# A change to a kernel

A Trainium2 kernel in raw Bass. Each change is traced through the code before it is run; then its result is given, and at the end why.

## The inputs

From the reference program:

~~~python
D_MODEL = 2048
BATCH = 1
SEQ = 512
DEPTH = 2
DEC_BATCH = 8
DEC_SEQ = 8
PAST_LEN = 2048
PAGE_SIZE = 128
D_A = D_MODEL // 2
HD_A = 64
N_Q_A = D_A // HD_A
N_KV_A = 4
GROUP_A = N_Q_A // N_KV_A
WINDOW = 128
D_B = D_MODEL // 2
DK_B = 128
DV_B = 128
H_B = D_B // DV_B
D_QKV_B = 2 * H_B * DK_B + H_B * DV_B
DN_CONV = 4
DN_CHUNK = 64
D_C = D_MODEL
CF_CONV = 31
N_EVEN = (DEPTH + 1) // 2
N_ODD = DEPTH // 2
D_IN_EVEN = N_Q_A * HD_A + 2 * N_KV_A * HD_A + D_A + D_QKV_B + 2 * H_B + D_B
D_IN_ODD = 3 * D_C
EPS = 1e-6
kernel_name = 'hybrid_swa_gdn_conformer_step'
_drawn_inputs = setup_inputs
def setup_inputs(seed: int = 0) -> dict:
    key = jax.random.key(seed)
    ks = jax.random.split(key, 24)
    f32 = jnp.float32
    def nrm(k, shape, scale):
        return jax.random.normal(k, shape, f32) * scale
    buf = min(WINDOW, PAST_LEN)
    dt = jnp.exp(jax.random.uniform(ks[12], (N_EVEN, H_B), f32, math.log(1e-3), math.log(1e-1)))
    return {
        'x_prompt': nrm(ks[0], (BATCH, SEQ, D_MODEL), 1.0),
        'x_sample': nrm(ks[1], (DEC_BATCH, DEC_SEQ, D_MODEL), 1.0),
        'cache_win_k': nrm(ks[2], (N_EVEN, DEC_BATCH, buf, N_KV_A, HD_A), 1.0),
        'cache_win_v': nrm(ks[3], (N_EVEN, DEC_BATCH, buf, N_KV_A, HD_A), 1.0),
        'state_dn': nrm(ks[4], (N_EVEN, DEC_BATCH, H_B, DK_B, DV_B), 0.1),
        'state_dn_conv': nrm(ks[5], (N_EVEN, DEC_BATCH, DN_CONV - 1, D_QKV_B), 1.0),
        'state_cf_conv': nrm(ks[6], (N_ODD, DEC_BATCH, CF_CONV - 1, D_C), 1.0),
        'norm_gain': 1.0 + nrm(ks[7], (DEPTH, D_MODEL), 0.02),
        'w_in_even': nrm(ks[8], (N_EVEN, D_MODEL, D_IN_EVEN), D_MODEL ** -0.5),
        'w_out_even': nrm(ks[9], (N_EVEN, D_A + D_B, D_MODEL), (D_A + D_B) ** -0.5),
        'attn_sinks': nrm(ks[10], (N_EVEN, N_Q_A), 0.5),
        'dn_conv_w': nrm(ks[11], (N_EVEN, DN_CONV, D_QKV_B), DN_CONV ** -0.5),
        'dn_a_log': jnp.log(jax.random.uniform(ks[13], (N_EVEN, H_B), f32, 1.0, 16.0)),
        'dn_dt_bias': dt + jnp.log(-jnp.expm1(-dt)),
        'dn_norm_gain': 1.0 + nrm(ks[14], (N_EVEN, DV_B), 0.02),
        'w_in_odd': nrm(ks[15], (N_ODD, D_MODEL, D_IN_ODD), D_MODEL ** -0.5),
        'w_out_odd': nrm(ks[16], (N_ODD, D_C, D_MODEL), D_C ** -0.5),
        'cf_conv_w': nrm(ks[17], (N_ODD, CF_CONV, D_C), CF_CONV ** -0.5),
        'cf_conv_b': nrm(ks[18], (N_ODD, D_C), 0.02),
        'cf_ln_gain': 1.0 + nrm(ks[19], (N_ODD, D_C), 0.02),
        'cf_ln_bias': nrm(ks[20], (N_ODD, D_C), 0.02),
        'final_norm_gain': 1.0 + nrm(ks[21], (D_MODEL,), 0.02),
    }
def setup_inputs(seed=0):
    import zlib
    import numpy as np
    out = dict(_drawn_inputs(seed))
    spreads = {}
    factors = {'attn_sinks': 32.622,
     'dn_norm_gain': 7.064,
     'cf_conv_b': 4.439,
     'cf_ln_gain': 31.198,
     'cf_ln_bias': 30.246,
     'final_norm_gain': 7.609}
    for name, (base, spread) in spreads.items():
        noise = np.random.default_rng([zlib.crc32(name.encode()), seed]).standard_normal(out[name].shape)
        drawn = base * np.exp(spread * noise) if base else spread * noise
        out[name] = jnp.asarray(drawn.astype(out[name].dtype))
    for name, factor in factors.items():
        out[name] = (out[name] * factor).astype(out[name].dtype)
    return out
~~~

## The kernel

This version passes the check below. Parts that the changes do not touch are left out, as marked.

~~~python
from contextlib import ExitStack
import numpy as np
import concourse.bass as bass
from concourse import mybir
F32 = mybir.dt.float32
F32R = mybir.dt.float32r
ALU = mybir.AluOpType
ACT = mybir.ActivationFunctionType
AX_X = mybir.AxisListType.X
P = 128
D = 2048
KT = D // P
NB, NT = 8, 8
SEQ = 512
NC = SEQ // P
# ... lines 16 to 19 left out
H = 8
W = 128
EPS = 1e-6
# ... lines 23 to 34 left out
C_ID, C_TRI, C_ONE = 0, 128, 256
C_NEG = C_CAU = 384
# ... lines 37 to 55 left out
class Steps:
    def __init__(self, sem, names):
        self.sem, self.names, self.index = sem, names, {n: i for i, n in enumerate(names)}
    def at(self, name, it=0):
        return it * len(self.names) + self.index[name] + 1
class Tally:
    def __init__(self, sem):
        self.sem, self.k = sem, 0
    def inc(self, ins):
        ins.then_inc(self.sem, 1)
        self.k += 1
# ... lines 67 to 85 stand in the diff
_groups = [["k_tok"], ["v_tok"], ["norm"], [], ["gram"], ["gcum"]] + [[]] * 7
SAMP_PLAN = [[(n, None) for n in g] for g in _groups] + [[] for _ in range(13, 48)]
for _g in range(H // 2):
    for _piece in range(4):
# ... lines 90 to 96 left out
SPE = counts([n if h is None else f"{n}{h}" for g in SAMP_PLAN for n, h in g])
SD = counts(["kg", "ssum", "vs", "dmask", "dmask2", "Mt", "Mtb", "attn", "mc", "solve", "Xt"]
            + [f"{s}{h}" for g in range(H // 2) for s, h in (("r", g), ("vp", g), ("o", g), ("S", 2 * g), ("S", 2 * g + 1))]
            + ["on"])
SA = counts(["sq", "decay"] + [f"{s}{g}" for g in range(H // 2) for s in ("ks", "q")] + ["osq"])
SP_ = counts(["gB", "nrm", "rn", "bn", "bp", "B"] + [f"vx{h}" for h in range(H)]
             + ["f1", "f2", "f3", "f4", "f5"])
SATT_PLAN = {1: "last_turn", 3: "last", 5: "scores", 11: "turn", 13: "turn_new", 16: "v_new0", 19: "weigh0", 22: "v_new1",
             25: "weigh1"}
# ... lines 106 to 114 stand in the diff
DVE_PLAN |= {31: ["on"]}
_at = {(n if h is None else f"{n}{h}"): i for i, g in enumerate(SAMP_PLAN) for n, h in g}
_at["low"] = _at["gcum"] + 3
_after = {"kg": "k_tok", "ssum": "norm", "vs": "v_tok", "dmask": "gcum", "dmask2": "gcum", "Mt": "gcum",
          "Mtb": "gcum", "attn": "gcum", "mc": "low", "solve": "low", "Xt": "low",
# ... lines 120 to 122 left out
_aact = {"sq": "k_tok", "decay": "gcum", "osq": f"o{H // 2 - 1}"}
# ... lines 124 to 131 left out
LN_SQ = {3: range(0, 6), 4: range(6, 12), 5: range(12, 16)}
LN_Y = {7: (0, 1), 8: (2, 3), 9: (4, 5), 10: (6, 7), 11: (8, 9)} | {k + 2: (k,) for k in range(10, 13)}
LN_Y |= {15: (13, 14)}
SAD = counts(["bias0", "bias1", "bias2", "max", "max2", "neg", "sub", "den", "inv", "prob", "turned_new",
# ... lines 136 to 142 stand in the diff
POOL_SUMS = POOL_TAPS - 1
assert POOL_TAPS % 3 == 0
ZRING = 7
LOW_LAG = (2, 12, 2, 2)
# ... lines 147 to 150 left out
NORM_START, NORM_VG, NORM_LN, NORM_END = 0, 2, 4, 5
# ... lines 152 to 156 left out
def split_order(turn):
    return [*range(6), *range(8, KT), 6, 7] if turn == 1 else list(range(KT))
def blk(c):
    return (c // 2) * HALF + (c % 2) * P
# ... lines 161 to 166 stand in the diff
        def sem(name):
            return ctx.enter_context(nc.semaphore(name))
        act_hi = sb("act_hi", [P, KT, TOK], F32R)
        act_lo = sb("act_lo", [P, KT, TOK], F32R)
# ... lines 171 to 176 left out
        small = sb("small", [P, 464])
        arena = sb("arena", [P, 12076])
        acc = ctx.enter_context(nc.psum_tensor("acc", [P, 2, 2, 512], F32))
        gp = ctx.enter_context(nc.psum_tensor("gp", [P, 4, 512], F32))
        ident, tri, ones = cst[:, C_ID:C_ID + P], cst[:, C_TRI:C_TRI + P], cst[:, C_ONE:C_ONE + P]
        negm, caus = cst[:, C_NEG:C_NEG + P], cst[:, C_CAU:C_CAU + 2 * P]
        cfw = par[:, P_CFW:P_CFW + KT * CF].rearrange("p (j t) -> p j t", t=CF)
        cfb = par[:, P_CFB:P_CFB + KT].unsqueeze(2)
# ... lines 185 to 188 left out
        def bank4(lo, n=1):
            return gp[:, lo:lo + n, :].rearrange("p b (c t) -> p (b c) t", t=P)
# ... lines 191 to 204 left out
        kqv = [kqv0, kqv1]
        kg = cut(SEQ).rearrange("p (c t) -> p c t", t=P)
        vs = cut(SEQ).rearrange("p (c t) -> p c t", t=P)
        attn = cut(SEQ).rearrange("p (c t) -> p c t", t=P)
# ... lines 209 to 214 left out
        samp = cut(H * 3 * NS).rearrange("p (h s t) -> p h s t", h=H, s=3)
        gates = cut(H * 35).rearrange("p (h k c) -> p h k c", h=H, k=7)
        KG, KNG, KEG, KNEG, KEK, KEL, KBETA = range(7)
        fa = full[:, 0:8, :].rearrange("p k t -> p (k t)")
# ... lines 219 to 231 stand in the diff
        cw = [small[:, 40:52], small[:, 52:64]]
        ssum, nrm, rn = small[:, 64:72], small[:, 72:80], small[:, 80:88]
        bp, bn = small[:, 88:92], small[:, 92:96]
        osum, f_a, f_b = small[:, 96:100], small[:, 100:104], small[:, 104:108]
# ... lines 236 to 241 left out
        def tiny(n):
            nonlocal cb
            cb += n
            assert cb <= 296
            return sm4[:, cb - n:cb]
        nmax, esum, esink, dsink = ([tiny(4), tiny(4)] for _ in range(4))
        amax, nmax_s, esum_s, amax_s, dsink_s = tiny(4), tiny(8), tiny(8), tiny(8), tiny(8)
        sos, ssum_s, nrm_s, rn_s = tiny(8), tiny(16)[0:NS], tiny(16)[0:NS], tiny(16)[0:NS]
        bn_s, bp_s, fa_s, fb_s = (tiny(8)[0:NS] for _ in range(4))
# ... lines 251 to 258 stand in the diff
        cst_in, par_in, prev_in = sem("cst_in"), sem("par_in"), sem("prev_in")
        raw_in = [sem("raw_in0"), sem("raw_in1")]
        whi_done, wlo_done = sem("whi_done"), sem("wlo_done")
        w_used = sem("w_used")
        acc_free = [sem("acc_free0"), sem("acc_free1")]
# ... lines 264 to 271 left out
        pe_h, dve_h = Steps(sem("pe_head"), PE_HEAD), Steps(sem("dve_head"), DVE_HEAD)
        act_h, pool_h = Steps(sem("act_head"), ACT_HEAD), Steps(sem("pool_head"), POOL_HEAD)
# ... lines 274 to 279 left out
        prep, prep_pe, prep_act = sem("prep"), sem("prep_pe"), sem("prep_act")
# ... lines 281 to 375 left out
        def per_row(ap, n):
            return ap.unsqueeze(2).to_broadcast([ap.shape[0], ap.shape[1], n])
        def per_group(ap, g):
            return ap.unsqueeze(1).to_broadcast([ap.shape[0], g, ap.shape[1]])
        @block.sync
        def _(sp):
# ... lines 382 to 401 left out
            def sampled_state(h):
                if h == 0:
                    sp.wait_ge(dve_h.sem, dve_h.at("y", H - 1))
                    sp.wait_ge(state_out, 16 * H)
                    sp.wait_ge(dnc_stored, 16)
                if h == 2:
                    sp.wait_ge(samp_dve, SD["Xt"])
# ... lines 409 to 458 left out
        def _(pe):
# ... lines 460 to 509 left out
            def spread_roots(norm, chunks=range(6)):
                pe.wait_ge(root_wide, norm + 1)
# ... lines 512 to 593 left out
            def gates_by_token():
                pe.wait_ge(ab_out, 1)
                pe.wait_ge(cst_in, 16)
                for c in range(NC):
                    pe.matmul(gp[:, 0, 16 * c:16 * c + 16], ab_t[:, c * P:(c + 1) * P], ab_sel, start=True, stop=True)
                pe.matmul(gp[0:NS, 0, 64:80], ab_t[:, SEQ:SEQ + NS], ab_sel, start=True, stop=True).then_inc(prep_pe, 1)
            def gate_sums():
                pe.wait_ge(prep, 2)
# ... lines 602 to 607 stand in the diff
                pe.matmul(gp[0:NS, 1, 72:80], cst[0:NS, C_ONES:C_ONES + NS], gks, start=True,
                          stop=True).then_inc(prep_pe, 1)
            def head_step(it, kb, name):
                kt, qt, vt = kqv[kb][:, 0, :], kqv[kb][:, 1, :], kqv[kb][:, 2, :]
                ck = lambda c: slice(c * P, (c + 1) * P)
                cd = lambda c: slice(c * HP2, (c + 1) * HP2)
                if name == "kv_tok":
                    pe.wait_ge(conv_silu, 3 * it + 3)
                    if not (isinstance(it, int) and it == 0):
                        pe.wait_ge(dve_h.sem, dve_h.at("y", it - 1))
                    else:
                        pe.wait_ge(prep, 4)
                    for c in range(NC):
# ... lines 621 to 634 stand in the diff
                        ins = pe.matmul(gp[:, 2 + c // 2, (c % 2) * 256:(c % 2) * 256 + 256], kt[:, ck(c)],
                                        kqv[kb][:, 0:2, ck(c)], start=True, stop=True)
                elif name[0] == "a":
                    l = int(name[1])
                    pe.wait_ge(pool_h.sem, pool_h.at(f"L{l}", it))
                    pe.wait_ge(dve_h.sem, dve_h.at("X" if l == FIRST else f"X{l - 1}", it))
                    for c in range(NC):
                        for h_ in diagonal if l < LEVELS - 1 else (upper,):
                            ins = pe.matmul(gp[h_, 1, cd(c)], mtl[l % 2][:, c, h_], x_d[:, c, :], start=True, stop=True)
                elif name[0] == "x":
                    l = int(name[1])
                    pe.wait_ge(act_h.sem, act_h.at(f"A{l}", it))
                    if l > FIRST:
                        pe.wait_ge(dve_h.sem, dve_h.at(f"T{l - 1}" if l - 1 in IN_BLOCKS else f"X{l - 1}", it))
                    if l < LEVELS - 1:
                        for c in range(NC):
# ... lines 651 to 654 left out
                        if l not in IN_BLOCKS:
                            for c in range(NC):
# ... lines 657 to 662 left out
                elif name == "o_chan":
                    pe.wait_ge(dve_h.sem, dve_h.at("on", it))
                    for c in range(NC):
                        ins = pe.transpose(gp[:, 0, ck(c)], on[:, c, :], ident)
                elif name[0:2] == "so":
                    c = int(name[2])
                    pe.wait_ge(dve_h.sem, dve_h.at(f"vp{c}", it))
                    pe.matmul(gp[:, 3, 0:P], kg[:, c, :], vp, start=True, stop=True)
                    ins = pe.matmul(gp[:, 0, 0:P], attn[:, c, :], vp, start=True, stop=True)
                elif name[0] == "s":
                    c = int(name[1])
                    pe.wait_ge(dve_h.sem, dve_h.at(f"o{c - 1}", it))
                    if c > 1:
                        pe.wait_ge(act_h.sem, act_h.at(f"q{c - 1}", it))
                    pe.matmul(gp[:, 0, 0:P], kt[:, ck(c)], st, start=True, stop=True)
                    ins = pe.matmul(gp[:, 1, 0:P], qt[:, ck(c)], st, start=True, stop=True)
                elif name[0] == "u":
                    c = int(name[1])
                    pe.wait_ge(dve_h.sem, dve_h.at(f"X{LEVELS - 1}" if c == 0 else f"r{c}", it))
                    ins = pe.matmul(gp[:, 2, 0:P], xt[:, c, :], vs[:, 0, :] if c == 0 else rr,
                                    start=True, stop=True)
                ins.then_inc(pe_h.sem, 1)
# ... lines 685 to 704 left out
            def samp_step(name, h=None):
                col = lambda h: slice((h % 4) * P, (h % 4 + 1) * P)
                sc = lambda h: slice(h * NS, (h + 1) * NS)
                if name == "k_tok":
                    pe.wait_ge(dve_h.sem, dve_h.at("y", H - 1))
# ... lines 710 to 712 left out
                elif name == "v_tok":
                    pe.wait_ge(samp_dve, SD["kg"])
                    for h in range(H):
                        ins = pe.transpose(gp[0:NS, 2 + h // 4, col(h)], samp[:, h, 2, :], ident)
                elif name == "norm":
                    pe.wait_ge(samp_act, SA["sq"])
# ... lines 719 to 722 left out
                elif name == "gram":
                    pe.wait_ge(samp_dve, SD["ssum"])
# ... lines 725 to 727 left out
                elif name == "gcum":
                    pe.wait_ge(samp_dve, SD["vs"])
                    pe.wait_ge(samp_pool, SP_["gB"])
# ... lines 731 to 733 left out
                elif name in ST_PIECES:
# ... lines 735 to 737 left out
                    if piece == 0:
                        pe.wait_ge(samp_dve, SD["dmask"] if g == 0 else SD[f"vp{g - 1}"])
# ... lines 740 to 745 left out
                elif name == "tr":
                    pe.wait_ge(samp_act, SA[f"ks{h}"])
                    pe.wait_ge(samp_dve, SD[f"S{2 * h - 1}"] if h else SD["attn"])
# ... lines 749 to 891 left out
            def out_section(n0, turn):
# ... lines 893 to 896 left out
                norm = NORM_VG if turn == 1 else NORM_END
# ... lines 898 to 934 left out
        def _(act):
            def copy(out, in_, scale=1.0):
                return act.activation(out, in_, ACT.Copy, scale=scale)
            def split_hi(m, s, half):
# ... lines 939 to 942 left out
                copy(w_hi[:, s, hs_], w_raw[:, half, :]).then_inc(whi_done, 1)
# ... lines 944 to 948 left out
            def act_split(turn, first=0, last=KT):
                for k in split_order(turn)[first:last]:
# ... lines 951 to 959 left out
                    copy(act_hi[:, k, :], full[:, k, :]).then_inc(ahi_done, 1)
            def half_split(turn, a, first, last):
                for k in range(first, last):
                    act.wait_ge(scaled, SCALED[turn] + KT * a + k + 1)
                    copy(act_hi[:, k, token_half(a)], full[:, k, token_half(a)]).then_inc(ahi_done, 1)
            def start_square(a, first, last):
                th = token_half(a)
                for k in range(first, last):
# ... lines 968 to 972 left out
                    act.activation(sqb4[k % 4][:, th], full[:, k, th], ACT.Square).then_inc(sq_done, 1)
# ... lines 974 to 985 left out
            copy(halves(ab_t[:, 0:SEQ]), gp[:, 2:4, 0:HP])
            copy(halves(ab_t[:, SEQ:TOK]), gp[:, 2:4, HP:HALF]).then_inc(ab_copied, 1)
            def head_act(it, kb, name):
                if name == "sq":
# ... lines 990 to 997 stand in the diff
                elif name[0] == "A":
                    l = int(name[1])
                    act.wait_ge(pe_h.sem, pe_h.at(f"a{l}", it))
                    a_ = gp[:, 1, 0:NC * HP2].rearrange("p (c t) -> p c t", t=HP2)
                    if l in IN_BLOCKS:
                        ins = copy(a1_d, a_)
                    elif l < LEVELS - 1:
                        for h_ in diagonal:
                            ins = copy(a1[h_, :, h_], a_[h_])
                    else:
                        ins = copy(a1_d[upper], a_[upper])
                elif name[0] == "q":
                    c = int(name[1])
                    act.wait_ge(pe_h.sem, pe_h.at(f"s{c}", it))
                    ins = copy(qs, gp[:, 1, 0:P], hs[:, KEG, c:c + 1])
                elif name == "osq":
                    act.wait_ge(dve_h.sem, dve_h.at("o3", it))
                    for c in range(NC):
                        ins = act.activation(o_sq[:, c, :], o_tok[:, c, :], ACT.Square, accum_out=osum[:, c:c + 1])
                ins.then_inc(act_h.sem, 1)
# ... lines 1018 to 1048 left out
            def evacuate_kv(j):
                tile_done((N_KV + j) // 2, (N_KV + j) % 2)
                if j == 0:
# ... lines 1052 to 1054 left out
                    act.wait_ge(pe_h.sem, pe_h.at("o_chan", H - 2))
                copy(halves(kv[:, j, :]), acc_of((N_KV + j) % 2)).then_inc(acc_free[(N_KV + j) % 2], 1)
            for ti in range(1, 4):
                for e in range(8):
                    next_split((1 + ti) // 2, (1 + ti) % 2, e)
                    if ti == 2 and e == 4:
                        act.wait_ge(prep, 1)
# ... lines 1062 to 1066 left out
                    if ti == 3 and e == 2:
                        act.wait_ge(prep, 3)
# ... lines 1069 to 1081 left out
            def query(j):
# ... lines 1083 to 1086 left out
                if j == 0:
                    act.wait_ge(dve_h.sem, dve_h.at("y", H - 1))
                copy(full[:, j, :].rearrange("p (a c) -> p a c", a=2), acc_of((N_Q + j) % 2)) \
                    .then_inc(acc_free[(N_Q + j) % 2], 1)
            def samp_act_step(name):
                if name == "sq":
                    act.wait_ge(samp_dve, SD["kg"])
# ... lines 1094 to 1107 left out
                elif name == "osq":
                    act.wait_ge(samp_dve, SD[f"o{H // 2 - 1}"])
                    act.wait_ge(samp_pe, SPE[f"o{H // 2 - 1}"])
                    for h in range(H):
                        ins = act.activation(osq_s[:, h, :], o_s[:, h, :], ACT.Square,
                                             accum_out=sos[:, h:h + 1])
                ins.then_inc(samp_act, 1)
            def att_exp(u):
# ... lines 1116 to 1119 left out
                for g in range(4):
                    act.activation(pr[:, g, lo:], pr[:, g, lo:], ACT.Exp, bias=nmax[u % 2][:, g:g + 1],
                                   accum_out=esum[u % 2][:, g:g + 1])
# ... lines 1123 to 1142 left out
            for t in range(16):
                n = N_Q + t
                for e in range(8):
# ... lines 1146 to 1149 left out
                    if slot == 1:
                        act.wait_ge(w_used, 2 * N_Q)
                        copy(halves(kv[:, 3, :]), acc_of(0)).then_inc(acc_free[0], 1)
# ... lines 1153 to 1169 left out
                    else:
                        for name in SATT_ACT.get(slot - SATT0, ()):
# ... lines 1172 to 1181 left out
                            elif name == "turned":
                                act.wait_ge(sa_pe, SAP["turn"])
                                copy(probT_s, bank4(0, 2)).then_inc(sa_act, 1)
# ... lines 1185 to 1198 left out
            def out_section(n0, turn):
                def post(j, jp, first=False):
# ... lines 1201 to 1204 left out
                    act.activation(sqb[jp], full[:, j, :], ACT.Square).then_inc(sq_done, 1)
# ... lines 1206 to 1224 left out
            def post_half(n0, turn, j, a):
# ... lines 1226 to 1231 left out
                act.activation(sqb[j % 2][:, th], full[:, j, th], ACT.Square).then_inc(sq_done, 1)
# ... lines 1233 to 1295 left out
            for t in range(KT + 1):
# ... lines 1297 to 1308 left out
                for k in LN_SQ.get(t, ()):
# ... lines 1310 to 1312 left out
                    act.activation(sqb[k % 2], full[:, k, :], ACT.Square).then_inc(ln_sq, 1)
# ... lines 1314 to 1330 left out
        def _(dve):
# ... lines 1332 to 1335 left out
            def tt(out, a, b, op):
                return dve.tensor_tensor(out, a, b, op)
            def stt(out, a, scalar, b, op0, op1):
                return dve.scalar_tensor_tensor(out=out, in0=a, scalar=scalar, in1=b, op0=op0, op1=op1)
            def ts(out, a, s0_, s1_=None, op0=ALU.mult, op1=None):
                if s1_ is None:
                    return dve.tensor_scalar(out, a, s0_, None, op0)
                return dve.tensor_scalar(out, a, s0_, s1_, op0, op1)
# ... lines 1344 to 1354 left out
            def token_norm(norm, sums):
                dve.wait_ge(norm_sum, sums)
                ts(ms6, gp[:, 3, 0:6], 1.0 / D, EPS, MUL, ADD).then_inc(var_ready, 1)
                dve.wait_ge(root, norm + 1)
                dve.tensor_copy(r6_wide, per_row(r6, P)).then_inc(root_wide, 1)
            def half_variance(norm, sums, a):
                dve.wait_ge(norm_sum, sums)
                bank, lo = (a, HALF + 3 * a) if norm - a == NORM_START else (3, 3 * a)
                ts(ms6[:, 3 * a:3 * a + 3], gp[:, bank, lo:lo + 3], 1.0 / D, EPS, MUL, ADD).then_inc(var_ready, 1)
            def half_roots(norm, a):
                dve.wait_ge(root, norm + 1)
                dve.tensor_copy(r6_half[a], per_row(r6[:, 3 * a:3 * a + 3], P)).then_inc(root_wide, 1)
# ... lines 1367 to 1386 left out
            ts(lb, par[:, P_LNB:P_LNB + KT], 0.5).then_inc(halved, 1)
            dve.wait_ge(wab_in, 16)
            tt(wab, wab, per_row(par[:, P_G0:P_G0 + KT], 32), MUL).then_inc(wab_scaled, 1)
# ... lines 1390 to 1416 left out
            def gate_inputs():
# ... lines 1418 to 1424 left out
                order(tt(xa, ab_tok[:, :, 0:8], per_group(par[:, P_DTB:P_DTB + 8], 5), ADD))
                fence()
                stt(xm, xa, -1.0, xa, MUL, ALU.min).then_inc(prep, 1)
            def gate_scalars():
# ... lines 1429 to 1431 left out
                stt(chan(KG), xa, -1.0, per_group(ea, 5), MUL, MUL)
                order(ts(chan(KBETA), tb, 0.5, 0.5, MUL, ADD))
                fence()
                tt(gmask, gates[0:NS, :, KG, 4].unsqueeze(2).to_broadcast([NS, H, NB]),
                   per_group(cst[0:NS, C_SEQ:C_SEQ + NB], H), MUL).then_inc(prep, 1)
            def gate_factors():
                dve.wait_ge(prep_pe, 2)
                gch = lambda lo: gp[:, 1, lo:lo + 32].rearrange("p (h c) -> p h c", h=H)
                for rows, c, gc, tot in ((slice(0, P), slice(0, 4), gch(0), gch(32)),
                                         (slice(0, NS), slice(4, 5), gp[0:NS, 1, 64:72].unsqueeze(2),
                                          gp[0:NS, 1, 72:80].unsqueeze(2))):
                    ts(gates[rows, :, KNG, c], gc, -1.0)
                    dve.tensor_copy(gates[rows, :, KEG, c], gc)
# ... lines 1445 to 1450 stand in the diff
                ts(gates[:, :, KNEG, :], gates[:, :, KEG, :], -1.0).then_inc(prep, 1)
            def conv_tap(hp, kb, j, tap):
                if tap == 0:
                    m, s = 2 * hp + (1 + j) // 2, (1 + j) % 2
# ... lines 1455 to 1459 left out
                w = cw[kb][:, 4 * j + tap:4 * j + tap + 1]
                a_, b_ = cin_p[:, tap:tap + SEQ], cin_s[:, :, tap:tap + NT]
                if tap == 0:
                    order(ts(conv_y[:, 0:SEQ], a_, w))
                    order(ts(dst_s, b_, w))
# ... lines 1465 to 1483 left out
            def blocks_mask(z, cols):
                m = cst[0:z.shape[0], C_BLK + P:C_BLK + P + cols].rearrange("p (b j) -> p b j", j=BLOCK)
                return m.unsqueeze(1).to_broadcast([z.shape[0], z.shape[1], cols // BLOCK, BLOCK])
            def solve_blocks(z, mc, row, prod_):
                ids_ = per_group(cst[0:z.shape[0], C_BLK + 2 * P:C_BLK + 2 * P + BLOCK], z.shape[1])
                ins = tt(z, ids_, mc, SUB)
                for i in range(BLOCK - 2, 0, -1):
# ... lines 1491 to 1493 left out
                    order(dve.stream_shuffle(row[:, :, cols], z[:, :, cols], [BLOCK * (l // BLOCK) + i for l in range(32)]))
                    fence()
                    order(tt(prod_[:, :, cols], row[:, :, cols], per_row(mc[:, :, i], BLOCK - 1 - i), MUL))
# ... lines 1497 to 1499 left out
            def head_dve(it, kb, name):
                pe_at = lambda n: dve.wait_ge(pe_h.sem, pe_h.at(n, it))
                col = lambda row, c: hs[:, row, c:c + 1]
                if name == "kg":
                    pe_at("kv_tok")
# ... lines 1505 to 1515 stand in the diff
                elif name == "Mt":
                    pe_at("gram")
                    dve.wait_ge(act_h.sem, act_h.at("decay", it))
                    dve.wait_ge(pool_h.sem, pool_h.at("bp", it))
                    for c in range(NC):
                        ins = stt(mt[:, c, :], gp[:, 2 + c // 2, (c % 2) * 256:(c % 2) * 256 + P], bp[:, c:c + 1],
                                  dec[:, c, :], MUL, MUL)
                elif name == "attn":
                    qk = gp[:, 2:4, :].rearrange("p b (c s t) -> p (b c) s t", s=2, t=P)[:, :, 1, :]
                    ins = tt(attn, qk, dec, MUL)
                elif name == "mc":
                    dve.wait_ge(pool_h.sem, pool_h.at("B", it))
                    ins = dve.tensor_reduce(mc_h, mtl[0].rearrange("p c (b j) -> p c j b", j=BLOCK), AX_X, ADD)
                elif name == "solve":
                    dve.wait_ge(dve_h.sem, dve_h.at("mc", it))
                    ins = solve_blocks(z_h, mc_h, row_h, prod_h)
                elif name == "Xt":
                    dve.wait_ge(dve_h.sem, dve_h.at("solve", it))
                    ins = tt(xt.rearrange("p c (b j) -> p c b j", j=BLOCK), blocks_wide(z_h, P),
                             blocks_mask(z_h, P), MUL)
                elif name == "X":
# ... lines 1537 to 1539 left out
                    dve.wait_ge(dve_h.sem, dve_h.at("Xt", it))
# ... lines 1541 to 1556 left out
                elif name[0] == "T":
                    dve.wait_ge(dve_h.sem, dve_h.at(f"X{name[1]}", it))
# ... lines 1559 to 1573 left out
                elif name[0] == "o" and name != "on":
# ... lines 1575 to 1577 left out
                    else:
                        dve.wait_ge(act_h.sem, act_h.at(f"q{c}", it))
# ... lines 1580 to 1584 left out
                elif name == "on":
                    dve.wait_ge(pool_h.sem, pool_h.at("f5", it))
# ... lines 1587 to 1592 left out
                ins.then_inc(dve_h.sem, 1)
# ... lines 1594 to 1618 left out
            def samp_dve_step(name):
                pe_at = lambda n: dve.wait_ge(samp_pe, SPE[n])
                own = lambda n: dve.wait_ge(samp_dve, SD[n])
# ... lines 1622 to 1631 left out
                elif name == "vs":
                    pe_at("v_tok")
                    dve.wait_ge(samp_pool, SP_["rn"])
# ... lines 1635 to 1642 left out
                elif name == "Mt":
                    pe_at("gram")
                    dve.wait_ge(samp_act, SA["decay"])
                    ins = tt(mt_s, wide(0), dec_s, MUL)
                elif name == "Mtb":
                    own("Mt")
                    dve.wait_ge(samp_pool, SP_["bp"])
# ... lines 1650 to 1652 left out
                elif name == "mc":
                    dve.wait_ge(samp_pool, SP_["B"])
# ... lines 1655 to 1717 left out
            def att_probs(u):
# ... lines 1719 to 1725 left out
                tt(pr, pr, per_row(esum[u % 2], 2 * P - lo), MUL).then_inc(probs, 1)
# ... lines 1727 to 1735 left out
            def samp_att(name):
                if name == "bias":
                    dve.wait_ge(sa_pe, SAP["scores"])
                    for i_, nb in enumerate((3, 3, 2)):
                        stt(prob_s[:, 3 * i_:3 * i_ + nb, :],
                            gp[:, i_, 0:136 * nb].rearrange("p (b t) -> p b t", b=nb), 0.125,
                            per_group(cst[:, C_WIN:C_WIN + W + NT], nb), MUL, ADD).then_inc(sa_dve, 1)
# ... lines 1743 to 1746 left out
                    ts(amax_s, amax_s, sink, None, ALU.max).then_inc(sa_dve, 1)
                    own("max2")
                    ts(nmax_s, amax_s, -1.0).then_inc(sa_dve, 1)
                    own("neg")
                    ts(dsink_s, nmax_s, sink, None, ADD).then_inc(sa_dve, 1)
                elif name == "prob":
# ... lines 1753 to 1757 left out
                    tt(prob_s, prob_s, per_row(esum_s, W + NT), MUL).then_inc(sa_dve, 1)
                elif name == "turned_new":
                    dve.wait_ge(sa_pe, SAP["turn_new"])
                    dve.tensor_copy(probT_n[0:NT], bank4(2, 2)[0:NT]).then_inc(sa_dve, 1)
# ... lines 1762 to 1773 left out
            own = lambda n_: dve.wait_ge(sa_dve, SAD[n_])
# ... lines 1775 to 1995 left out
        def _(pool):
# ... lines 1997 to 2000 left out
            def tt(out, a, b, op=ALU.mult):
                return pool.tensor_tensor(out, a, b, op)
            def copy(out, a):
                one = ones[0:a.shape[0], 0:1]
                return tt(out, a, (one if len(a.shape) == 2 else one.unsqueeze(2)).to_broadcast(list(a.shape)))
# ... lines 2006 to 2014 left out
            def inverse_root(norm, cols=slice(0, 6)):
                pool.wait_ge(var_ready, norm + 1)
# ... lines 2017 to 2045 left out
            dnw = par[:, P_DNW:P_DNW + 12 * H].rearrange("p (h t) -> p h t", h=H)
            def put_prev(hp, kb, j):
                if not (isinstance(hp, int) and hp == 0 and j == 0):
                    pool.wait_ge(conv_done, 3 * hp + j)
# ... lines 2050 to 2055 stand in the diff
                pool.wait_ge(prev_put, 3 * hp + (j + 1))
                copy(dnc[:, 3 * hp + j, 0, :], cin_p[:, SEQ:SEQ + 3])
                copy(dnc[:, 3 * hp + j, 1:9, :], cin_s[:, :, NT:NT + 3]).then_inc(last_taken, 1)
            def head_pool(it, name):
                own = lambda n: pool.wait_ge(pool_h.sem, pool_h.at(n, it))
                dv = lambda n: pool.wait_ge(dve_h.sem, dve_h.at(n, it))
                if name == "scalars":
                    if isinstance(it, int) and it == 0:
                        pool.wait_ge(prep, 4)
# ... lines 2065 to 2073 stand in the diff
                elif name == "rn":
                    own("nrm")
                    ins = tt(rn, ssum, nrm)
                elif name == "bn":
                    ins = tt(bn, hs[:, KBETA, 0:4], nrm[:, 0:4])
                elif name == "bp":
                    own("bn")
                    ins = tt(bp, bn, nrm[:, 0:4])
                elif name == "B":
                    dv("Mt")
                    ins = tt(mtl[0], mt, per_group(cst[:, C_BLK:C_BLK + P], 4))
                elif name[0] == "L":
                    l = int(name[1])
                    dv("Mt" if l == 3 else "mc")
                    if l >= FIRST + 2:
                        pool.wait_ge(pe_h.sem, pe_h.at(f"a{l - 2}", it))
                    lo = C_LVL + (l - FIRST) * P
                    ins = tt(mtl[l % 2], mt, per_group(cst[:, lo:lo + P], 4))
                elif name == "f1":
                    pool.wait_ge(act_h.sem, act_h.at("osq", it))
                    ins = tt(f_a, osum, nrm[:, 4:8])
                elif name == "f2":
                    own("f1")
                    ins = tt(f_b, f_a, nrm[:, 4:8])
                elif name == "f3":
                    own("f2")
                    ins = tt(f_a, f_b, eps_p2[:, 0:4], ALU.add)
                elif name == "f4":
                    own("f3")
                    ins = tt(f_b, f_a, mh[:, 0:4], ALU.pow)
                else:
                    own("f4")
                    ins = tt(f_a, f_b, nrm[:, 4:8])
                ins.then_inc(pool_h.sem, 1)
            def head_unit(hp, it=None, kb=0, convs=True):
                for ti in range(4):
                    for e in range(8):
# ... lines 2111 to 2121 stand in the diff
            head_unit(1, 0, 0)
            for i in range(0, 3):
                head_unit(2 * i + 2, 2 * i + 1, 1)
                head_unit(2 * i + 3, 2 * i + 2, 0)
# ... lines 2126 to 2128 left out
            def samp_pool_step(name):
                own = lambda n: pool.wait_ge(samp_pool, SP_[n])
                kq = lambda ap, j: ap.rearrange("p (h s) -> p h s", s=2)[:, :, j]
                if name == "gB":
                    pool.wait_ge(dve_h.sem, dve_h.at("y", H - 1))
                    ins = copy(gB_s, per_row(gates[0:NS, :, KG, 4], NS))
                elif name == "nrm":
                    pool.wait_ge(samp_dve, SD["ssum"])
                    ins = tt(nrm_s, ssum_s, mh[0:NS, 0:16], ALU.pow)
                elif name == "rn":
                    own("nrm")
                    ins = tt(rn_s, ssum_s, nrm_s)
                elif name == "bn":
                    ins = tt(bn_s, gates[0:NS, :, KBETA, 4], kq(nrm_s, 0))
# ... lines 2143 to 2155 left out
                elif name == "f1":
                    pool.wait_ge(samp_act, SA["osq"])
# ... lines 2158 to 2181 left out
            pool.dma_start(win_v, v_tok[:, NC - 1].rearrange("p r d -> p (r d)")).then_inc(out_small, 16)
            pool.wait_ge(kc_in, 16)
            for r in range(2):
                pool.dma_start(win_k[r], kv[:, 2 * r, blk(NC - 1):blk(NC - 1) + P]).then_inc(out_small, 16)
# ... lines 2186 to 2382 left out
~~~

## The check

Each version is built for the chip and then run in the instruction-level simulator with its race detector on. The run must end, and the outputs must be finite and agree with the reference within bounds. A version can fail by a data race, a semaphore race, a deadlock, NaN or inf, wrong values, a read of memory that it has not written, or a refusal by the build. The simulator fills memory that was never written with NaN and refuses most reads of bytes that still belong to an earlier tile.

## Change 1, to the kernel above

~~~diff
--- before.py
+++ after.py
@@ -67,19 +67,19 @@
     def now(self):
         return self.k
 LV = range(FIRST, LEVELS)
-PE_HEAD = (["kv_tok", "gcum", "norm", "gram"] + [f"{s}{i}" for i in LV for s in ("a", "x")]
+PE_HEAD = (["kv_tok", "norm", "gram"] + [f"{s}{i}" for i in LV for s in ("a", "x")]
            + ["u0", "so0"] + [f"{s}{c}" for c in range(1, NC) for s in ("s", "u", "so")] + ["o_chan"])
 IN_BLOCKS = range(FIRST, 5)
 assert LEVELS == 7
-DVE_HEAD = (["kg", "dmask", "ssum", "vs", "Mt", "attn", "mc", "solve", "Xt", "X"]
+DVE_HEAD = (["dmask", "ssum", "vs", "Mt", "attn", "kg", "mc", "solve", "Xt", "X"]
             + [n for i in LV for n in [f"X{i}"] + [f"T{i}"] * (i in IN_BLOCKS)]
             + ["vp0", "S0", "o0"] + [f"{s}{c}" for c in range(1, NC) for s in ("r", "vp", "S", "o")]
             + ["on", "y"])
-ACT_HEAD = ["sq", "decay"] + [f"A{i}" for i in LV] + [f"q{c}" for c in range(1, NC)] + ["osq"]
-POOL_HEAD = (["scalars", "gB", "nrm", "rn", "bn", "bp", "B"] + [f"L{i}" for i in LV]
+ACT_HEAD = ["sq", "ksq", "decay"] + [f"A{i}" for i in LV] + [f"q{c}" for c in range(1, NC)] + ["osq"]
+POOL_HEAD = (["scalars", "nrm", "rn", "bn", "bp", "B"] + [f"L{i}" for i in LV]
              + ["f1", "f2", "f3", "f4", "f5"])
-PE_PLAN = {1: "kv_tok", 2: "gcum", 3: "norm", 4: "gram"}
-PE_PLAN |= {11 + i: n for i, n in enumerate(PE_HEAD[4:-1])}
+PE_PLAN = {1: "kv_tok", 2: "norm", 3: "gram"}
+PE_PLAN |= {11 + i: n for i, n in enumerate(PE_HEAD[3:-1])}
 def counts(names):
     return {n: i + 1 for i, n in enumerate(names)}
 ST_PIECES = ("st_a", "st_b", "st_c", "st")
@@ -106,9 +106,9 @@
 SAP = counts(list(SATT_PLAN.values())[2:])
 SATT_ACT = {2: ["last"], 3: ["last_out"], 8: ["exp"], 12: ["turned"], 17: ["v_new0"], 23: ["v_new1"]}
 PE_AT = {n: i for i, n in PE_PLAN.items()}
-ACT_PLAN = {1: ["sq"], 2: ["decay"]} | {PE_AT[f"a{i}"]: [f"A{i}"] for i in LV}
+ACT_PLAN = {1: ["sq", "ksq"], 2: ["decay"]} | {PE_AT[f"a{i}"]: [f"A{i}"] for i in LV}
 ACT_PLAN |= {PE_AT[f"s{c}"]: [f"q{c}"] for c in range(1, NC)} | {30: ["osq"]}
-DVE_PLAN = {1: ["kg"], 2: ["dmask"], 3: ["ssum"], 4: ["vs", "Mt", "attn"], 6: ["mc", "solve", "Xt", "X"]}
+DVE_PLAN = {2: ["dmask", "ssum"], 3: ["vs", "Mt", "attn", "kg"], 5: ["mc", "solve", "Xt", "X"]}
 DVE_PLAN |= {PE_AT[f"x{i}"]: [f"X{i}"] + [f"T{i}"] * (i in IN_BLOCKS) for i in LV} | {PE_AT["u0"]: ["vp0"], PE_AT["so0"]: ["S0", "o0"]}
 for _c in range(1, NC):
     DVE_PLAN |= {PE_AT[f"s{_c}"]: [f"r{_c}"], PE_AT[f"u{_c}"]: [f"vp{_c}"], PE_AT[f"so{_c}"]: [f"S{_c}", f"o{_c}"]}
@@ -136,7 +136,7 @@
               "out0", "out1"])
 SAA = counts(["exp", "turned", "v_new0", "v_new1"])
 SATT_DVE = {5: "bias", 10: "prob", 14: "turned_new", 20: "out0", 26: "out1"}
-POOL_PLAN = {0: ["scalars", "gB"], 3: ["nrm", "rn", "bn", "bp"], 4: ["B"], 7: ["L3"], 8: ["L4"]}
+POOL_PLAN = {0: ["scalars"], 2: ["nrm", "rn", "bn", "bp"], 3: ["B"], 6: ["L3"], 7: ["L4"]}
 POOL_PLAN |= {PE_AT[f"a{l - 2}"] + 1: [f"L{l}"] for l in range(5, LEVELS)} | {30: ["f1", "f2", "f3", "f4", "f5"]}
 DVE_TAPS = 16
 POOL_TAPS = CF - DVE_TAPS
@@ -161,6 +161,7 @@
 def hybrid_step(nc, x, wt, w_ab, const, param, dn_prev, state_in, k_cache, v_cache, cf_prev,
                 y, win_k, win_v, dn_out, dnc_out, cf_out, cfs_out, swk_out, swv_out, sdn_out):
     x1_dram = nc.dram_tensor("x1_scratch", (KT, P, TOK), F32, kind="Internal").ap()
+    g_dram = nc.dram_tensor("gate_rows", (H, SEQ), F32, kind="Internal").ap()
     with ExitStack() as ctx:
         def sb(name, shape, dt=F32):
             return ctx.enter_context(nc.sbuf_tensor(name, shape, dt))
@@ -219,13 +220,14 @@
         dec = fa[:, 0:512].rearrange("p (c t) -> p c t", t=P)
         mt = fa[:, 512:1024].rearrange("p (c t) -> p c t", t=P)
         mtl = [fa[:, 1024 + 512 * i:1536 + 512 * i].rearrange("p (c t) -> p c t", t=P) for i in range(2)]
-        gB = fa[:, 2048:2560].rearrange("p (c t) -> p c t", t=P)
+        g_row = fa[:, 2048:2560].rearrange("p (c t) -> p c t", t=P)
+        g_turned = arena[0:H, 10364:10876]
         x_d, a1_d = (fa[:, 2560 + 256 * i:2816 + 256 * i].rearrange("p (c t) -> p c t", t=HP2) for i in range(2))
         xt = fa[:, 3072:3584].rearrange("p (c t) -> p c t", t=P)
         lower, upper = slice(0, HP2), slice(HP2, P)
         diagonal = (lower, upper)
-        sqkq = fa[:, 3584:4608].rearrange("p (s t) -> p s t", s=2)
-        sqkq_c = fa[:, 3584:4608].rearrange("p (s c t) -> p (s c) t", s=2, t=P)
+        q_sq = fa[:, 3584:4096]
+        k_sq = fa[:, 4096:4608].rearrange("p (c t) -> p c t", t=P)
         o_sq = fa[:, 4096:4608].rearrange("p (c t) -> p c t", t=P)
         on = fa[:, 3584:4096].rearrange("p (c t) -> p c t", t=P)
         hs = small[:, 0:35].rearrange("p (k c) -> p k c", k=7)
@@ -251,8 +253,10 @@
         egl_s = tiny(64).rearrange("p (h b) -> p h b", h=H)
         sos = sos[0:NS]
         eps_p2 = tiny(8)
+        ksum = tiny(4)
         mh = mhalf
         x_in = [[sem(f"x_in{a}_{i}") for i in range(8)] for a in range(2)]
+        g_stored, g_in = sem("gate_rows_stored"), sem("gate_row_in")
         wab_in, wab_scaled, ident_in = sem("wab_in"), sem("wab_scaled"), sem("ident_in")
         ab_copied, ab_out = sem("ab_copied"), sem("ab_out")
         sq_taken = sem("sq_taken")
@@ -602,6 +606,8 @@
                 gk = gates[:, :, KG, 0:4]
                 gks = gates[0:NS, :, KG, 4]
                 pe.matmul(gp[:, 1, 80:144], ones[0:NS, :], gmask.rearrange("p h b -> p (h b)"), start=True, stop=True)
+                for c in range(NC):
+                    pe.matmul(gp[0:H, 2, c * P:(c + 1) * P], gates[:, :, KG, c], tri, start=True, stop=True)
                 pe.matmul(gp[:, 1, 0:32], tri, gk, start=True, stop=True)
                 pe.matmul(gp[:, 1, 32:64], ones, gk, start=True, stop=True)
                 pe.matmul(gp[0:NS, 1, 64:72], cst[0:NS, C_TRIS:C_TRIS + NS], gks, start=True, stop=True)
@@ -621,14 +627,10 @@
                         pe.transpose(gp[:, 0, ck(c)], kt[:, ck(c)], ident)
                     for c in range(NC):
                         ins = pe.transpose(gp[:, 1, ck(c)], vt[:, ck(c)], ident)
-                elif name == "gcum":
-                    pe.wait_ge(pool_h.sem, pool_h.at("gB", it))
-                    for c in range(NC):
-                        ins = pe.matmul(gp[:, 2, ck(c)], gB[:, c, :], tri, start=True, stop=True)
                 elif name == "norm":
                     pe.wait_ge(act_h.sem, act_h.at("sq", it))
-                    for c in range(8):
-                        ins = pe.matmul(gp[:, 3, c:c + 1], sqkq_c[:, c, :], ones[:, 0:1], start=True, stop=True)
+                    for c in range(NC):
+                        ins = pe.matmul(gp[:, 3, c:c + 1], q_sq[:, ck(c)], ones[:, 0:1], start=True, stop=True)
                 elif name == "gram":
                     pe.wait_ge(dve_h.sem, dve_h.at("ssum", it))
                     for c in range(NC):
@@ -990,8 +992,14 @@
                     act.wait_ge(conv_silu, 3 * it + 3)
                     if not (isinstance(it, int) and it == 0):
                         act.wait_ge(pe_h.sem, pe_h.at("o_chan", it - 1))
-                    ins = act.activation(sqkq, kqv[kb][:, 0:2, :], ACT.Square)
+                    ins = act.activation(q_sq, kqv[kb][:, 1, :], ACT.Square)
+                elif name == "ksq":
+                    act.wait_ge(pe_h.sem, pe_h.at("kv_tok", it))
+                    for c in range(NC):
+                        ins = act.activation(k_sq[:, c, :], gp[:, 0, c * P:(c + 1) * P], ACT.Square,
+                                             accum_out=ksum[:, c:c + 1])
                 elif name == "decay":
+                    act.wait_ge(pool_h.sem, pool_h.at("scalars", it))
                     act.wait_ge(dve_h.sem, dve_h.at("dmask", it))
                     for c in range(NC):
                         ins = act.activation(dec[:, c, :], dec[:, c, :], ACT.Exp, bias=hs[:, KNG, c:c + 1])
@@ -1445,6 +1453,7 @@
                     order(dve.tensor_copy(gates[rows, :, KEL, c], tot))
                     fence()
                     order(tt(gates[rows, :, KEK, c], tot, gates[rows, :, KNG, c], ADD))
+                dve.tensor_copy(g_turned, gp[0:H, 2, :])
                 dve.tensor_copy(egl_s, gp[:, 1, 80:144].rearrange("p (h b) -> p h b", h=H)).then_inc(prep, 1)
             def gate_minus():
                 dve.wait_ge(prep_act, 2)
@@ -1505,11 +1514,13 @@
                     dve.wait_ge(pool_h.sem, pool_h.at("scalars", it))
                     ins = tt(kg, bank4(0), per_row(hs[:, KEK, 0:4], P), MUL)
                 elif name == "dmask":
-                    pe_at("gcum")
-                    ins = tt(dec, bank4(2), per_group(negm, 4), ADD)
+                    dve.wait_ge(g_in, 16 * (it + 1))
+                    ins = tt(dec, g_row, per_group(negm, 4), ADD)
                 elif name == "ssum":
                     pe_at("norm")
-                    ins = ts(ssum, gp[:, 3, 0:8], EPS, None, ADD)
+                    dve.wait_ge(act_h.sem, act_h.at("ksq", it))
+                    ts(ssum[:, 0:4], ksum, EPS, None, ADD)
+                    ins = ts(ssum[:, 4:8], gp[:, 3, 0:4], EPS, None, ADD)
                 elif name == "vs":
                     dve.wait_ge(pool_h.sem, pool_h.at("rn", it))
                     ins = tt(vs, bank4(1), per_row(rn[:, 0:4], P), MUL)
@@ -2050,6 +2061,9 @@
                 if j == 0:
                     copy(cw[kb], dnw[:, hp, :])
                 copy(cin_s[:, :, 0:3], dnc[:, 3 * hp + j, 1:9, :]).then_inc(prev_put, 1)
+            def gate_row(it):
+                row = g_dram[it].unsqueeze(0).to_broadcast([P, SEQ])
+                pool.dma_start(g_row, row.rearrange("p (c t) -> p c t", t=P)).then_inc(g_in, 16)
             def take_last(hp, j):
                 m, s = 2 * hp + (1 + j) // 2, (1 + j) % 2
                 pool.wait_ge(acc_free[s], m + 1)
@@ -2065,9 +2079,6 @@
                     else:
                         pool.wait_ge(dve_h.sem, dve_h.at(f"o{NC - 1}", it - 1))
                     ins = copy(hs, gates[:, it])
-                elif name == "gB":
-                    own("scalars")
-                    ins = copy(gB, per_row(hs[:, KG, 0:4], P))
                 elif name == "nrm":
                     dv("ssum")
                     ins = tt(nrm, ssum, mh[:, 0:8], ALU.pow)
@@ -2111,11 +2122,20 @@
                         if it is not None:
                             for name in POOL_PLAN.get(8 * ti + e, ()):
                                 head_pool(it, name)
+                            if 8 * ti + e == 9 and it < H - 1:
+                                pool.wait_ge(dve_h.sem, dve_h.at("dmask", it))
+                                gate_row(it + 1)
                             if 8 * ti + e == 29:
                                 pool.wait_ge(dve_h.sem, dve_h.at(f"S{NC - 1}", it))
                                 pool.dma_start(dn_out[it], st).then_inc(state_out, 16)
                         if convs and ti and e == 1:
                             take_last(hp, ti - 1)
+                        if hp == 0 and (ti, e) == (3, 2):
+                            pool.wait_ge(prep, 3)
+                            pool.dma_start(g_dram, g_turned).then_inc(g_stored, 16)
+                        if hp == 0 and (ti, e) == (3, 6):
+                            pool.wait_ge(g_stored, 16)
+                            gate_row(0)
                         if convs and (ti == 0 or e == 5) and 8 * ti + e in (0, 13, 21):
                             put_prev(hp, 1 - kb, ti)
             head_unit(0, kb=1)
~~~

### Trace

1. The diff, hunk by hunk.
- Tables: PE_HEAD loses "gcum", POOL_HEAD loses "gB", ACT_HEAD gains "ksq", and DVE "kg" moves behind "attn". The slot plans shift to match.
- New DRAM `g_dram` (8, 512); `g_row` on old gB bytes `fa[2048:2560]`; `g_turned = arena[0:H, 10364:10876]`.
- `sqkq` splits into `q_sq` (`fa[3584:4096]`) and `k_sq` (`fa[4096:4608]`). New `ksum = tiny(4)` and semaphores `g_stored`, `g_in`.
- `gate_sums`: four matmuls into `gp[0:H, 2, ...]`.
- PE "gcum" is removed; "norm" makes four columns.
- ACT: "sq" squares q only; "ksq" squares bank 0 with `accum_out`; "decay" gains a wait on "scalars".
- DVE: copy to `g_turned`; "dmask" reads `g_row`; "ssum" becomes two instructions.
- Pool: `gate_row`, the store, the loads, and "gB" removed.

2. Do the step counters still match the issue order? DVE slots 2, 3, 5 issue dmask, ssum / vs, Mt, attn, kg / mc, solve, Xt, X, which is the order of DVE_HEAD. Pool issues scalars (0), nrm, rn, bn, bp (2), B (3), L3 (6), L4 (7). ACT issues sq, ksq, decay. `PE_HEAD[3:-1]` still begins at "a" of FIRST, at slot 11. Each two-instruction step increments once, on its last instruction. The counts agree.

3. Are the gate rows the same numbers? Old gB[:, c, :] as stationary against `tri` gave sum over p of KG[p,c]*tri[p,t] on every row. The new `gates[:, :, KG, c]`, 128 x 8, against `tri` gives that sum in row h. Four chunks of 128 fp32 fill exactly bank 2's 2 KiB. Each is started with start=True, and no group accumulates, so cleared bits in that bank do no harm. `gate_sums` waits `prep` 2, which follows the write of KG in `gate_scalars`. The values match.

4. Bank 2 around that write. The earlier printed reader is ACT's copy of `gp[:, 2:4]` into `ab_t`. `gates_by_token`, ahead on PE, waits `ab_out` and reads `ab_t`. The producer of `ab_out` is left out. DVE reads bank 2 in `gate_factors` after `prep_pe` 2, the increment on the last matmul; the Trainium skill states that matmuls complete in program order. The next printed PE write to bank 2 is gram(0), behind kv_tok(0)'s wait for `prep` 4, hence behind the copy.

5. Storing `g_turned`. The copy stands before the egl_s copy that raises `prep` to 3, on DVE's in-order queue. Pool at hp 0, slot 26, waits `prep` 3 and stores. At slot 30 it waits `g_stored` 16, then loads row 0. The skill requires exactly this completion wait between dependent DMAs. Could slot 26 stall what makes `prep` 3? That value needs gate work on DVE, ACT and PE; Pool's put_prev (slots 0, 13, 21) and take_last (slot 25) are already issued. No printed cycle appears. Columns 10364:10876 lie inside the 12076-wide arena; the cuts that would show their neighbours are left out.

6. Is `fa[2048:2560]` free at slot 30 of unit 0, earlier than gB was first written? Those columns are `full` tiles 3 and 4, read by the splits to act_hi/act_lo. Pool has passed take_last(0, 2): m = 1, s = 1, `acc_free[1]` at 2. That evacuation follows a projection over the split activations, so the printed copies from `full` are behind it. The same chain reaches dmask(0)'s write of `dec` through `g_in`.

7. The `g_in` loop. Row 0 loads in unit 0, and dmask(0) waits 16. At slot 9 of it=0 Pool waits dmask(0), then loads row 1; dmask(1) waits 32. At it=3 row 4 loads and dmask(4) waits 80. At it=6 row 7 loads and dmask(7) waits 128; at it=7 the guard `it < H - 1` skips. Only one load is in flight at a time, so no increment of another load fills a wait. The wait on dmask closes the overwrite of `g_row`. The zero-step repeat is in the source, which the skill allows.

8. Removing "gB" removes `own("scalars")`. Does Pool's "bn" now read `hs` without a wait on the write? The ssum chain no longer passes through scalars. But "rn" comes before "bn" and waits `pool_h.at("nrm", it)`, which for it=0 is 2. Pool's semaphore reaches 2 only when scalars and nrm have both incremented, so that line covers `hs`. ACT's bias read of `hs[:, KNG]` lost the gcum chain too; the new wait on "scalars" replaces it. DVE "kg" keeps its own.

9. "ksq" reads bank 0. It waits kv_tok(it), whose increment is on the last transpose. DVE's only early read of bank 0 is kg, now behind ssum, which waits "ksq". So ACT and DVE never meet in that bank. Norm writes bank 3, another bank. The token-major chunk summed over its free axis is the squared norm of k, and columns 0:4 k, 4:8 q keep the old order.

10. Moving kg: can PE overwrite bank 0 before it? The next head steps are a/x, beginning behind DVE "X", which is after kg. Bank 0's printed later writers, among them so, s and o_chan, are later still. Banks 2 and 3 are read by Mt and attn, also before X. The first reader of `kg`, so0, waits vp0, also later.

11. Reuse of scratch. `k_sq` shares bytes with `o_sq`: osq(it-1) leads to f5, on, y(it-1), kv_tok(it), then ksq(it). `q_sq` shares with `on`: sq waits o_chan(it-1). `ksum` is rewritten after kv_tok(it), which is behind y(it-1) and so behind ssum(it-1). dmask(it) overwrites `dec` after attn(it-1): Pool's L4 waited mc(it-1) before issuing the load that dmask awaits.

12. Bank 3 without gcum's waits: norm follows kv_tok(it) on PE, which waits y(it-1) or `prep` 4. Gram waits ssum, so the reader of norm's columns in bank 3 is done.

13. A new stall? In slot 1 ACT waits kv_tok(it). That needs conv_silu 3it+3, which "sq" already awaited just before, and y(it-1). The old DVE slot-1 kg already sat behind that y. Then norm needs sq; ssum needs norm and ksq; gram needs ssum; decay needs dmask; Mt needs gram, decay and bp; B needs Mt. No back edge is found. The exact slot of y is left out.

14. Space. The printed tiny calls come to 228 columns before, 232 with ksum, against 296; the starting cb is left out. Operands are legal: no Pool instruction or DMA touches PSUM, and partitions start at 0.

15. Weighing. Nothing printed fails. The riskiest new access is the broadcast load into `g_row`, closed by `dve.wait_ge(g_in, 16 * (it + 1))` and Pool's wait on dmask. What remains is the hard-coded `g_turned` columns, whose neighbours are unprinted. The forecast is that it passes.

Verdict before the run: it passes the check (chance of passing: 79 in 100).

### Result

The version passed the check. It also gave the right result on a Trainium2 chip.

## Why change 1 passed

A near version failed with a data race:

~~~text
RaceCondition: Single-core race (core 0)
READ(small) without proper synchronization with prior op WRITE(small) which is Pool instruction #54, but this READ is only synchronized with Pool instructions through #49.
Prior Instruction I-23743 :  PL TensorTensor wait:S[prep]>=4 out=[dt.float32@small_set:[[464, 128], [1, 35]]] in=[dt.float32@arena_set+10084:[[12076, 128], [1, 35]], dt.float32@cst_set+256:[[1772, 128], [0, 7], [0, 5]]] op=AluOpType.mult  update:S[pool_head]++1
[cut]
~~~

From that version to this one:

~~~diff
--- before.py
+++ after.py
@@ -1000,4 +1000,5 @@
                                              accum_out=ksum[:, c:c + 1])
                 elif name == "decay":
+                    act.wait_ge(pool_h.sem, pool_h.at("scalars", it))
                     act.wait_ge(dve_h.sem, dve_h.at("dmask", it))
                     for c in range(NC):
~~~

The result comes from a copy whose ordering chain the change removed. Pool's "scalars", `ins = copy(hs, gates[:, it])`, fills `hs`, and ACT's "decay" reads `bias=hs[:, KNG, c:c + 1]`. In the kernel before the change, Pool's "gB" waited `own("scalars")`. PE's "gcum" waited "gB", DVE's "dmask" waited "gcum", and "decay" waited "dmask", so four steps carried the order.

Now "dmask" waits `g_in` for a loaded row. That load is issued before "scalars", so it says nothing of the copy. The added line `act.wait_ge(pool_h.sem, pool_h.at("scalars", it))` carries the order instead.

The near version lacks that line alone. Its message names the prior write as a Pool TensorTensor into `small` with shape `[1, 35]` and `wait:S[prep]>=4`, which is "scalars" at `it == 0`. The read was synchronized with Pool only through #49, while the copy is #54. The reader's line is cut, so it is likely "decay", which is where the line was added.

The deciding rule is the checker's, stated in the message and in line with the Trainium skill on engines: they run unsynchronized, and a cross-engine read needs a wait that covers its write.

The trace in hindsight. The forecast was right. Step 8 decided it: it listed what left with "gB", followed the lost order to ACT's read of `hs[:, KNG]`, and named the wait that replaces it, which is the line the near version lacks. It also closed "bn" through "rn" and `pool_h.at("nrm", it)`, which is 2 at it=0.

The recount gives 228 and 232 columns, and waits of 16, 32, 80 and 128.

Steps 4, 5, 13 and 14 left something to unprinted lines: the producer of `ab_out`, the neighbours of `g_turned`, the slot of "y" and the starting `cb`. The pass with the race detector on, and the right result on the chip, leave no fault shown in any of them.

To carry over. When a step is removed from a chain of semaphore waits, list every later read that the chain ordered by transitivity, on other engines too, and find for each the wait that now covers its write. A wait on a load issued before that write does not.
